# A change to a kernel

A Trainium2 kernel in raw Bass. Each change is traced through the code before it is run; then its result is given, and at the end why.

## The inputs

From the reference program:

~~~python
D_MODEL = 2048
BATCH = 1
SEQ = 256
DEPTH = 2
N_EVEN = (DEPTH + 1) // 2
N_ODD = DEPTH // 2
A_HEAD_DIM = 64
A_HEADS = D_MODEL // 128
A_KV_HEADS = A_HEADS // 8
A_WIDTH = A_HEADS * A_HEAD_DIM
A_KV_WIDTH = A_KV_HEADS * A_HEAD_DIM
WINDOW = 128
A_BLOCK = 128
ROPE_THETA = 10000.0
B_HEAD_DIM = 128
B_HEADS = (D_MODEL // 2) // B_HEAD_DIM
B_WIDTH = B_HEADS * B_HEAD_DIM
B_CHUNK = 16
LB_FLOOR = 1e-30
C_HEAD_DIM = 128
C_HEADS = D_MODEL // C_HEAD_DIM
C_WIDTH = C_HEADS * C_HEAD_DIM
C_BLOCK = 128
EVEN_SPLITS = [A_WIDTH, A_KV_WIDTH, A_KV_WIDTH, A_WIDTH, B_WIDTH, B_WIDTH, B_WIDTH, B_WIDTH]
EVEN_IN = sum(EVEN_SPLITS)
EVEN_MIX = A_WIDTH + B_WIDTH
ODD_IN = 4 * C_WIDTH
EPS = 1e-6
DEPTH_2 = 1
CHUNK = 64
MIX_WIDTH = D_MODEL
SSD_HEAD_DIM = 64
SSD_INNER = MIX_WIDTH // 2
SSD_HEADS = SSD_INNER // SSD_HEAD_DIM
SSD_GROUPS = 2
SSD_STATE = 128
SSD_CONV = 4
SSD_CONV_DIM = SSD_INNER + 2 * SSD_GROUPS * SSD_STATE
FOX_HEAD_DIM = 64
Q_BLOCK = 128
PEER_HEADS = 8
def setup_inputs(seed=0):
    out = dict(first_inputs(seed))
    for name, value in second_inputs(seed + 1).items():
        if name != "x":
            out[name + "_2"] = value
    return out
def setup_inputs(seed=0):
    import zlib
    import numpy as np
    out = dict(_drawn_inputs(seed))
    spreads = {}
    factors = {'q_norm_a': 8.0,
     'k_norm_a': 8.0,
     'sinks_a': 27.459,
     'g_norm_b': 3.469,
     'ln_odd': 2.881,
     'conv_b_2': 2.722,
     'ssd_norm_w_2': 18.788,
     'ln2_w_2': 16.911,
     'lnf_w_2': 7.884,
     'ln1_w_2': 4.268}
    for name, (base, spread) in spreads.items():
        noise = np.random.default_rng([zlib.crc32(name.encode()), seed]).standard_normal(out[name].shape)
        drawn = base * np.exp(spread * noise) if base else spread * noise
        out[name] = __import__('jax').numpy.asarray(drawn.astype(out[name].dtype))
    for name, factor in factors.items():
        out[name] = (out[name] * factor).astype(out[name].dtype)
    return out
~~~

## The kernel

This version passes the check below. Parts that the changes do not touch are left out, as marked.

~~~python
from contextlib import ExitStack
import numpy as np
import concourse.bass as bass
from concourse import mybir
F32 = mybir.dt.float32
F32R = mybir.dt.float32r
U32 = mybir.dt.uint32
BF16 = mybir.dt.bfloat16
ALU = mybir.AluOpType
ACT = mybir.ActivationFunctionType
AX = mybir.AxisListType
P = 128
T = 256
# ... lines 14 to 16 left out
NW = 512
# ... lines 18 to 21 left out
B_HEADS, B_HD = 8, 128
C_HEADS, C_HD = 16, 128
S_HEADS, S_HD, S_STATE = 16, 64, 128
F_HEADS, F_HD = 16, 64
LEVELS = 7
PE_HEADS, PE_KEYS, PE_TOP = 8, 128, 16
PICKS = PE_HEADS * PE_TOP
# ... lines 29 to 40 left out
V_GN = 92
V_ROWS = 93
V_CW = 93
V_COLS = V_CW + 48
# ... lines 45 to 71 left out
A_PREPARE, A_PREPARE_STEPS = 29, 15
# ... lines 73 to 104 left out
class Chain:
    def __init__(self, eng, sem):
        self.eng, self.sem, self.n = eng, sem, 0
    def link(self, ins):
        self.n += 1
        ins.then_inc(self.sem, 1)
        self.eng.wait_ge(self.sem, self.n)
def two_blocks(nc, a, out):
    ctx = ExitStack()
    with ctx:
        def sb(name, shape, dt=F32):
            return ctx.enter_context(nc.sbuf_tensor(name, shape, dt))
        def sem(name):
            return ctx.enter_context(nc.semaphore(name))
        with ExitStack() as layers:
            def layer_sb(name, shape, dt=F32):
                return layers.enter_context(nc.sbuf_tensor(name, shape, dt))
            HH = layer_sb("HH", [P, KT, T], F32R)
            HL = layer_sb("HL", [P, KT, T], F32R)
            WH = layer_sb("WH", [P, 8, NW], F32R)
            WL = layer_sb("WL", [P, 8, NW], F32R)
            RAW = layer_sb("RAW", [P, 4, 2048])
# ... lines 127 to 132 stand in the diff
        ID = sb("ID", [P, P])
        LE = sb("LE", [P, P])
        GT = sb("GT", [P, P])
        ONES = sb("ONES", [P, P])
        NTRI = sb("NTRI", [P, P])
        NONES = sb("NONES", [P, P])
        AMASK = sb("AMASK", [P, 384])
        FMASK = sb("FMASK", [P, 384])
        COLS = sb("COLS", [P, V_COLS])
        ROPE = sb("ROPE", [P, 2, MT, 32])
# ... lines 143 to 148 stand in the diff
            const_in vec_in masks vec_t cols_set x_in lnf_in out_done eps_set act_chain dve_chain pool_chain
            w_full0 w_full1 w_full2 w_full3 wh_done wl_done ws_used tile_free
            n_rstd n_sq n_sum n_x n_t n_h n_l y_ready y_h y_l
# ... lines 152 to 158 stand in the diff
            k_in k_t k_c q_s q_sc tk_iota tk_idx tk_e tk_g ln_in
            u_row0 u_row1 u_row2 u_row3 u_row4 u_row5 v_row0 v_row1 v_row2 v_row3 v_row4 v_row5
            u_dot p_gelu p_coef p_diag v_used o_add
            """.split()
        s = {n: sem(n) for n in names}
        A_QN, A_KN, A_SINK, S_DTB, S_AL, F_FB, S_DSK, S_DSKC = 0, 64, 128, 144, 160, 176, 192, 152
        DSK = SM[:, 0:8]
# ... lines 166 to 185 stand in the diff
        CN = WORK[:, 3456:3840]
# ... lines 187 to 193 stand in the diff
        S_AEX, S_DT, F_TMP, S_TMP = WORK[:, 3712:3728], WORK[:, 3728:3760], WORK[:, 3760:3792], WORK[:, 3792:3824]
        def chan(tile0, kt):
            return BIG[:, tile0 + kt // 4, (kt % 4) * T:(kt % 4 + 1) * T]
# ... lines 197 to 199 left out
        DIAG = WORK[:, 3328:3840].rearrange("p (b t) -> p b t", b=4)
# ... lines 201 to 206 left out
        block = ctx.enter_context(nc.Block())
        @block.sync
        def _(sp):
            def load_tile(r, i, parity, first):
# ... lines 211 to 213 left out
                for j in range(4):
                    if r["base"] > 0 or not first:
                        sp.wait_ge(s["wl_done"], 8 * (t - 1) + 2 * (j + 1))
                    dst = RAW[:, j, :].rearrange("p (k n) -> p k n", k=4)[:, :, 0:r["width"]]
                    c = bass.ds(r["c0"] + i * r["width"], r["width"])
                    sp.dma_start(dst, src[:, 4 * j:4 * j + 4, c]).then_inc(s[f"w_full{j}"], 16)
# ... lines 220 to 239 left out
        def _(pool):
# ... lines 241 to 266 left out
            pool.sem_inc(s["masks"], 1)
            for tile, v in ((ONES, 1.0), (LE, 1.0), (GT, 1.0), (NTRI, -1.0), (NONES, -1.0),
                            (AMASK, 0.0), (FMASK, 0.0)):
                link(pool.memset(tile[:, :], v))
            select(LE[:, :], ALU.is_ge, 0.0, 0, [[1, P]], -1)
            select(GT[:, :], ALU.is_gt, 0.0, 0, [[-1, P]], 1)
            select(NTRI[:, :], ALU.is_ge, 0.0, 0, [[-1, P]], 1)
            select(AMASK[:, 0:P], ALU.is_ge, NEG, 0, [[-1, P]], 1)
            select(AMASK[:, P:2 * P], ALU.is_gt, NEG, 0, [[1, P]], -1)
# ... lines 276 to 282 stand in the diff
                ms = MS[:, l, :].rearrange("p (b s r) -> p b s r", b=nb, s=2)
                select(ms[:, :, 1, :], ALU.is_ge, 0.0, -h, [[-2 * h, nb], [0, h]], 1)
                select(ms[:, :, 1, :], ALU.is_ge, 0.0, h, [[2 * h, nb], [1, h]], -1)
                select(ms[:, :, 0, :], ALU.is_gt, 0.0, 0, [[-2 * h, nb], [-1, h]], 1)
                select(ms[:, :, 0, :], ALU.is_gt, 0.0, h, [[2 * h, nb], [0, h]], -1)
                mk = MK[:, l, :].rearrange("p (b s r) -> p b s r", b=nb, s=2)
# ... lines 289 to 291 left out
            select(MK[:, LEVELS, :], ALU.is_equal, 0.0, 0, [[-1, P]], 1)
# ... lines 293 to 295 left out
            pool.sem_inc(s["masks"], 1)
# ... lines 297 to 305 left out
            for u in range(2 * B_HEADS):
                h, m = u // 2, u % 2
# ... lines 308 to 317 stand in the diff
                    pool.tensor_tensor(KX, ex[:, 7, :], k, ALU.mult).then_inc(s["b_kx"], 1)
            pool.wait_ge(s["y_l"], 16)
# ... lines 320 to 324 left out
            pool.sem_inc(s["c_mask"], 1)
# ... lines 326 to 329 left out
            for i in range(F_HEADS + 2):
                if i < F_HEADS:
# ... lines 332 to 335 left out
                    pool.tensor_scalar(g[:, 0:P], GT[:, :], lf[:, 0, h:h + 1], None, ALU.mult)
                    pool.tensor_scalar(g[:, P:256], ONES[:, :], lf[:, 1, h:h + 1], None, ALU.mult)
                    pool.tensor_scalar(g[:, 256:384], GT[:, :], lf[:, 1, h:h + 1], None, ALU.mult)\
# ... lines 339 to 372 left out
        def _(act):
# ... lines 374 to 376 left out
            def leave(r, i, parity, t):
# ... lines 378 to 381 left out
                for b in range(2):
                    ps = bank[2 * parity + b]
                    if kind == "gate":
                        dst, src = DTF[:, r["dest"], b, :], ps[:, 0:16]
                    elif kind == "tok" or kind in ("chan", "silu", "scaled", "eighth"):
                        w = r["width"]
                        dst = BIG[:, bass.ds(r["dest"] + i, 1), b * 512:b * 512 + w].rearrange("p o n -> p (o n)")
                        src = ps[:, 0:w]
                    if kind == "silu":
                        ins = act.activation(dst, src, ACT.Silu)
                    elif kind == "scaled":
                        ins = act.activation(dst, src, ACT.Copy, scale=float(C_HD) ** -0.5)
                    elif kind == "eighth":
                        ins = act.activation(dst, src, ACT.Copy, scale=float(F_HD) ** -0.5)
                    else:
                        ins = act.activation(dst, src, ACT.Copy)
                ins.then_inc(s["tile_free"], 1)
# ... lines 399 to 445 left out
            def y_high(c, kt=None):
                act.wait_ge(s["y_ready"], c + 1)
                act.activation(HH[:, c % 16 if kt is None else kt, :], YB[:, c % 2, :], ACT.Copy).then_inc(s["y_h"], 1)
            def y_high_eight(c, kt, tiles):
                act.wait_ge(s["y_ready"], c + 8)
                act.activation(HH[:, kt:kt + 8, :], tiles.rearrange("p a (b t) -> p (a b) t", t=T), ACT.Copy)\
                    .then_inc(s["y_h"], 8)
# ... lines 453 to 455 left out
            def a_copy(g):
                act.wait_ge(s["qk_t"], g + 1)
                dst = qT[:, 2 * g:2 * g + 2, :] if g < 4 else kT[:, :, :]
                act.activation(dst, bank[4 + g % 4][:, :].rearrange("p (k t) -> p k t", k=2), ACT.Copy)\
                    .then_inc(s["qk_c"], 1)
            def attend_step(p, i, S, probs, pt, sinks):
# ... lines 462 to 475 left out
                if 2 <= i <= 17:
# ... lines 477 to 480 left out
                    act.activation(pt[:, h % 2, :], bank[6][:, 0:384], ACT.Copy).then_inc(s[p + "ptc"], 1)
# ... lines 482 to 495 left out
            def bounds_step(i):
                if i == 0:
                    act.wait_ge(s["b_vec"], 1)
                    link(act.activation(SM[:, 52:60], SM[:, 44:52], ACT.Exp))
                    act.sem_inc(s["b_vec"], 1)
                else:
                    act.wait_ge(s["b_vec"], 3)
                    link(act.activation(SM[:, 68:76], SM[:, 68:76], ACT.Ln, scale=2.0 ** 64))
                    link(act.activation(SM[:, 76:84], SM[:, 60:68], ACT.Ln, scale=-1.0, bias=SM[:, 23:24]))
                    act.sem_inc(s["b_vec"], 1)
            def gates_step(i):
# ... lines 507 to 509 left out
                if part == 0:
                    act.wait_ge(s["tile_free"], 8 + c)
                    link(act.activation(x, b_f[:, cols], ACT.Abs))
                    link(act.activation(x, x, ACT.Exp, scale=-1.0))
                    act.activation(x, x, ACT.Ln, bias=SM[:, 23:24]).then_inc(s["b_e"], 1)
                elif part == 1:
                    act.wait_ge(s["b_vec"], 6)
                    act.wait_ge(s["b_lsg"], c + 1)
                    for h in range(4 * c, 4 * c + 4):
                        act.activation(b_f[:, h * T:(h + 1) * T], B_TMP[h % 4], ACT.Exp,
                                       bias=SM[:, 76 + h:77 + h]).then_inc(s["b_kin"], 1)
                else:
                    act.wait_ge(s["b_ml"], 4 * (c + 1))
# ... lines 523 to 526 left out
                    act.activation(x, x, ACT.Ln, bias=SM[:, 23:24]).then_inc(s["b_x"], 1)
# ... lines 528 to 538 left out
            def log_decays(u):
                act.wait_ge(s["b_lt"], u + 1)
                if u >= 2:
                    act.wait_ge(s["b_es"], u - 1)
# ... lines 543 to 548 stand in the diff
                if i is not None:
                    bounds_step(i)
                i = step_at(place, B_GATES, 4, 6)
                if i is not None:
                    gates_step(i)
                for n, phase_ in ((1, "even_out"), (2, "odd_out"), (3, "two_out")):
                    if place == 8 * last_tile(phase_) + 7:
                        fetch_ln()
                    t0 = last_tile(phase_) - 3
                    j = step_at(place, 8 * (t0 + 1) + 6, 8, 3)
                    if j is not None:
                        act.wait_ge(s["tile_free"], t0 + j + 1)
                        square_chunk(n, j)
                i = step_at(place, C_FIRST + C_ACT_LAG, 3, C_STEPS)
                if i is not None:
                    stick_step(i)
                if place == A_PREPARE + 4:
# ... lines 566 to 569 left out
                    act.sem_inc(s["aq_ready"], 1)
                if place == A_TURN + ACT_LAG:
# ... lines 572 to 597 left out
            act.activation(COLS[:, 0:V_ROWS], bank[0][:, 0:V_ROWS], ACT.Copy)
            act.activation(COLS[:, V_CW:V_COLS], bank[0][:, V_ROWS:V_ROWS + 48], ACT.Copy).then_inc(s["cols_set"], 1)
# ... lines 600 to 602 left out
            def decays(u):
                act.wait_ge(s["b_es"], u + 1)
                if u == 1:
                    act.wait_ge(s["y_l"], 8)
                if u >= 2:
                    act.wait_ge(s["b_qe"], u - 1)
                    act.wait_ge(s["b_ke"], u - 1)
                    act.wait_ge(s["b_kx"], u // 2)
                for b in range(2):
                    ins = act.activation(B_EX[u % 2][:, 512 * b:512 * (b + 1)], bank[b][:, :], ACT.Exp)
                ins.then_inc(s["b_ex"], 1)
            def head_square(h):
                act.wait_ge(s["b_ov"], h + 1)
                if h >= 1:
                    act.wait_ge(s["b_ss"], h)
                act.activation(BSQ, bank[5 + 2 * (h % 2)][:, 0:T], ACT.Square).then_inc(s["b_sq"], 1)
            def head_rms(h):
                act.wait_ge(s["b_ss"], h + 1)
                if h >= 1:
# ... lines 622 to 646 stand in the diff
            norm_high(1)
            phase("odd_in")
            for g in range(4):
                act.wait_ge(s["y_ready"], 16 + 4 * (g + 1))
                act.activation(HH[:, 4 * g:4 * g + 4, :], BIG[:, g, :].rearrange("p (b t) -> p b t", t=T), ACT.Copy)\
                    .then_inc(s["y_h"], 4)
            phase("odd_out")
            act.wait_ge(s["tile_free"], last_tile("odd_out") + 1)
# ... lines 655 to 660 left out
            act.wait_ge(s["masks"], 2)
            act.wait_ge(s["s_a"], 1)
            def after(h):
# ... lines 664 to 666 left out
                act.activation(g[:, 0:P], GT[:, :], ACT.Copy, scale=acol[:, 0, h:h + 1])
                act.activation(g[:, P:256], ONES[:, :], ACT.Copy, scale=acol[:, 1, h:h + 1])
                act.activation(g[:, 256:384], GT[:, :], ACT.Copy, scale=acol[:, 1, h:h + 1]).then_inc(s["s_ag"], 1)
# ... lines 670 to 693 left out
            for g in range(2):
                act.wait_ge(s["y_ready"], 44 + 4 * g)
# ... lines 696 to 698 left out
            act.wait_ge(s["tile_free"], last_tile("two_out") + 1)
# ... lines 700 to 703 left out
            for g in range(4):
                act.wait_ge(s["k_t"], g + 1)
                act.activation(kTp[:, g * 512:(g + 1) * 512], bank[4 + g][:, :], ACT.Copy).then_inc(s["k_c"], 1)
            SC = BIG[:, 8:12, :].rearrange("p a b -> p (a b)")
            for g in range(8):
                act.wait_ge(s["q_s"], g + 1)
                act.activation(SC[:, g * 512:(g + 1) * 512], bank[g % 4][:, :], ACT.Copy).then_inc(s["q_sc"], 1)
# ... lines 711 to 745 left out
        def _(dve):
# ... lines 747 to 749 left out
            def leave(r, i, parity, t):
# ... lines 751 to 753 left out
                for m in range(MT):
                    x = XR[:, m, bass.ds(r["c0"] + i * NW, NW)]
                    ins = dve.tensor_tensor(x, x, bank[2 * parity + m][:, :], ALU.add)
                ins.then_inc(s["tile_free"], 1)
# ... lines 758 to 800 left out
            def y_wait(c):
                if c >= 2:
                    dve.wait_ge(s["y_l"], c - 1)
            def y_low(c, kt=None):
                kt = c % 16 if kt is None else kt
                dve.wait_ge(s["y_h"], c + 1)
                dve.tensor_tensor(HL[:, kt, :], YB[:, c % 2, :], HH[:, kt, :].bitcast(F32),
                                  ALU.subtract).then_inc(s["y_l"], 1)
# ... lines 809 to 825 left out
                    dve.wait_ge(s["tile_free"], 3)
# ... lines 827 to 909 left out
                    dve.sem_inc(s["b_vec"], 1)
# ... lines 911 to 918 left out
                    dve.sem_inc(s["b_vec"], 1)
# ... lines 920 to 923 left out
                    dve.sem_inc(s["b_vec"], 2)
            def gates_step(i):
# ... lines 926 to 928 left out
                if part == 0:
                    dve.wait_ge(s["b_e"], c + 1)
                    link(dve.scalar_tensor_tensor(x, f, 0.0, x, ALU.min, ALU.subtract))
                    for h in range(4):
                        hs = slice(h * T, (h + 1) * T)
                        ins = dve.tensor_tensor(B_TMP[h], x[:, hs], f[:, hs], ALU.subtract)
# ... lines 935 to 943 left out
                else:
                    dve.wait_ge(s["b_x"], c + 1)
                    for h in range(4):
                        xh = x[:, h * T:(h + 1) * T]
                        dve.tensor_tensor(xh, xh, B_TMP[h], ALU.add).then_inc(s["b_logf"], 1)
                    dve.wait_ge(s["b_logf"], 4 * (c + 1))
# ... lines 950 to 953 left out
            def stick_step(i):
                if i < C_HEADS:
# ... lines 956 to 962 left out
                    dve.scalar_tensor_tensor(sp_, bank[4 + h % 2][:, 0:384], 0.0, C_T[:, h % 2, :], ALU.max,
                                             ALU.add).then_inc(s["c_sp"], 1)
# ... lines 965 to 972 left out
                if i >= 3:
                    h = i - 3
                    dve.wait_ge(s["c_pv"], h + 1)
                    dve.tensor_copy(chan(0, h), bank[6 + h % 2][:, 0:T]).then_inc(s["c_out"], 1)
            def c_gate(g):
                dve.wait_ge(s["tile_free"], ODD_TILE + 13 + g)
                dve.wait_ge(s["c_out"], 4 * (g + 1))
                dve.tensor_tensor(BIG[:, g, :], BIG[:, g, :], BIG[:, 12 + g, :], ALU.mult).then_inc(s["y_ready"], 4)
# ... lines 981 to 986 left out
            def convolve(k):
# ... lines 988 to 991 left out
                for back in (1, 2, 3):
                    ins = dve.scalar_tensor_tensor(y[:, back:T], x[:, 0:T - back], tap(3 - back), y[:, back:T],
# ... lines 994 to 996 left out
                    else:
                        ins.then_inc(s["s_conv"], 1)
            def beside(place):
# ... lines 1000 to 1020 left out
                if place == F_GATE:
                    dve.wait_ge(s["tile_free"], TWO_TILE + 3)
                    link(dve.tensor_tensor(f_lf.rearrange(two, m=2), DTF[:, 1, :, :], per_head(F_FB), ALU.add))
                    dve.tensor_scalar(f_lf, f_lf, -1.0, None, ALU.mult).then_inc(s["f_v"], 1)
                if place == F_GATE + 4:
                    dve.wait_ge(s["f_e"], 1)
                    link(dve.scalar_tensor_tensor(f_lf, f_lf, 0.0, F_TMP, ALU.max, ALU.add))
                    dve.tensor_scalar(f_lf, f_lf, -1.0, None, ALU.mult).then_inc(s["f_lf"], 1)
                if place == S_GATE:
                    dve.wait_ge(s["tile_free"], TWO_TILE + 8)
                    dve.tensor_tensor(s_dt.rearrange(two, m=2), DTF[:, 0, :, :], per_head(S_DTB), ALU.add)\
                        .then_inc(s["s_dt"], 1)
                if place == S_GATE + 4:
                    dve.wait_ge(s["s_e"], 1)
                    link(dve.scalar_tensor_tensor(S_DT, s_dt, 0.0, S_TMP, ALU.max, ALU.add))
                    link(dve.tensor_scalar(S_AEX, S_AEX, -1.0, None, ALU.mult))
                    dve.tensor_tensor(s_dt.rearrange(two, m=2), S_DT.rearrange(two, m=2),
                                      S_AEX.unsqueeze(1).broadcast_to([P, 2, 16]), ALU.mult).then_inc(s["s_a"], 1)
                k = step_at(place, S_CONV, 1, 12)
                if k is not None:
                    dve.wait_ge(s["tile_free"], TWO_TILE + 9 + k // 4)
                    convolve(k)
            link(dve.memset(SM[:, 22:23], EPS))
# ... lines 1044 to 1087 stand in the diff
            c_gate(3)
            def c_low(g):
                dve.wait_ge(s["y_h"], 16 + 4 * (g + 1))
                dve.tensor_tensor(HL[:, 4 * g:4 * g + 4, :], BIG[:, g, :].rearrange("p (b t) -> p b t", t=T),
                                  HH[:, 4 * g:4 * g + 4, :].bitcast(F32), ALU.subtract).then_inc(s["y_l"], 4)
# ... lines 1093 to 1097 left out
            dve.wait_ge(s["tile_free"], last_tile("two_in") + 1)
            DT = S_DT
            XD = BIG[:, 14:16, :].rearrange("p a b -> p (a b)").rearrange("p (m h d) -> p m h d", m=2, h=16)
            for g in range(4):
                m, hh = g // 2, g % 2
                dve.wait_ge(s["s_xt"], g + 1)
                dve.tensor_tensor(XD[:, m, 8 * hh:8 * hh + 8, :],
                                  bank[g % 2][:, :].rearrange("p (h d) -> p h d", h=8),
                                  DT[:, 16 * m + 8 * hh:16 * m + 8 * hh + 8].unsqueeze(2).broadcast_to([P, 8, 64]),
                                  ALU.mult).then_inc(s["s_xd"], 1)
            CB = WORK[:, 2688:3456].rearrange("p (g c) -> p g c", g=2)
            for g in range(2):
                dve.wait_ge(s["s_cb"], g + 1)
                dve.tensor_tensor(CB[:, g, 0:P], bank[2 + g][:, 0:P], LE[:, :], ALU.mult)
# ... lines 1112 to 1118 left out
            dve.wait_ge(s["masks"], 2)
# ... lines 1120 to 1136 left out
            def ssd_low(g):
                dve.wait_ge(s["y_h"], 44 + 4 * g)
                dve.tensor_tensor(HL[:, 4 * g:4 * g + 4, :], BIG[:, g, :].rearrange("p (b t) -> p b t", t=T),
                                  HH[:, 4 * g:4 * g + 4, :].bitcast(F32), ALU.subtract).then_inc(s["y_l"], 4)
            for g in range(2):
                dve.wait_ge(s["s_rs"], g + 1)
                for j in range(4 * g, 4 * g + 4):
                    z = ZS[:, j * T:(j + 1) * T]
                    dve.scalar_tensor_tensor(z, z, COLS[:, V_SSDN + j:V_SSDN + j + 1], S_RS[g],
                                             ALU.mult, ALU.mult).then_inc(s["y_ready"], 1)
# ... lines 1147 to 1258 left out
        def _(pe):
            def mm(dst, lhsT, rhs, start, stop):
                return pe.matmul(dst, lhsT, rhs, start=start, stop=stop, skip_group_check=True)
            inputs = {"even_in": ("n_l", 0), "even_out": ("y_l", 0), "odd_in": ("n_l", 16), "odd_out": ("y_l", 16),
                      "two_in": ("n_l", 32), "two_out": ("y_l", 40), "peer_q": ("n_l", 48)}
            def tile(r, i, parity, first):
# ... lines 1265 to 1267 left out
                for sub in range(8):
                    beside(8 * t + sub)
                    if sub == 0 and (r["base"] >= 2 or i >= 2):
                        pe.wait_ge(s["tile_free"], t - 1)
# ... lines 1272 to 1275 left out
                    for kk in range(2):
# ... lines 1277 to 1279 left out
                        if toks:
                            for m in range(MT):
                                ms = slice(m * P, (m + 1) * P)
                                dst = bank[2 * parity + m][:, 0:w]
                                mm(dst, HH[:, kt, ms], WH[:, sl, 0:w], kt == 0, False)
                                mm(dst, HL[:, kt, ms], WH[:, sl, 0:w], False, False)
                                ins = mm(dst, HH[:, kt, ms], WL[:, sl, 0:w], False, last)
                        else:
                            for c in range(4):
                                cs = slice(c * P, (c + 1) * P)
                                dst = bank[2 * parity + c // 2][:, (c % 2) * T:(c % 2 + 1) * T]
                                mm(dst, WH[:, sl, cs], HH[:, kt, :], kt == 0 and c % 2 == 0, False)
                                mm(dst, WH[:, sl, cs], HL[:, kt, :], False, False)
                                ins = mm(dst, WL[:, sl, cs], HH[:, kt, :], False, last)
                    ins.then_inc(s["ws_used"], 1)
            xn = BIG[:, 0:4, :].rearrange("p (m a) b -> p m (a b)", m=2)
            def norm_t(n):
                for g in range(8):
# ... lines 1298 to 1301 left out
                    for kk in range(2):
                        for m in range(MT):
                            c0 = (2 * g + kk) * P
                            ins = pe.transpose(bank[4 + g % 4][:, kk * T + m * P:kk * T + (m + 1) * P],
# ... lines 1306 to 1309 left out
                pe.wait_ge(s["tile_free"], last_tile(name) + 1)
# ... lines 1311 to 1315 left out
            def a_turn(g):
                if g == 4:
                    pe.wait_ge(s["qk_c"], 1)
                for kk in range(2):
                    for m in range(MT):
# ... lines 1321 to 1326 left out
                        ins = pe.transpose(bank[4 + g % 4][:, kk * T + m * P:kk * T + (m + 1) * P], src, ID[:, :])
                ins.then_inc(s["qk_t"], 1)
            def attend_step(p, i, score, probs, pt, value, c0):
# ... lines 1330 to 1334 left out
                if 2 <= i <= 17:
# ... lines 1336 to 1339 left out
                    for b in range(3):
                        ins = pe.transpose(bank[6][:, b * P:(b + 1) * P], probs[:, h % 2, b * P:(b + 1) * P],
                                           ID[:, :])
                    ins.then_inc(s[p + "pt"], 1)
                if i >= 3:
# ... lines 1345 to 1347 left out
                    if h % 2 == 0 and j >= 1:
                        pe.wait_ge(s["y_ready"], c0 + j)
# ... lines 1350 to 1367 left out
                    pe.wait_ge(s["tile_free"], TWO_TILE + 5)
# ... lines 1369 to 1376 left out
                    pe.wait_ge(s["tile_free"], TWO_TILE + 6 + h // 8)
# ... lines 1378 to 1381 left out
            def stick_step(i):
                if i < C_HEADS:
                    h = i
                    ps = bank[4 + h % 2]
                    q, k = chan(0, h), chan(4, h)
                    if h == 0:
                        pe.wait_ge(s["tile_free"], ODD_TILE + 8)
# ... lines 1389 to 1399 left out
                if i >= 3:
# ... lines 1401 to 1403 left out
                        pe.wait_ge(s["tile_free"], ODD_TILE + 9 + h // 4)
# ... lines 1405 to 1407 left out
                    w = C_W[:, h % 2, :]
                    mm(o[:, 0:T], c_value(h, 0), w[:, 0:T], True, False)
# ... lines 1410 to 1417 stand in the diff
                if place == B_TURN:
                    pe.wait_ge(s["a_soft"], A_HEADS)
                    pe.wait_ge(s["b_logf"], B_HEADS)
                    log_decays(0)
                i = step_at(place, C_FIRST, 3, C_STEPS)
                if i is not None:
                    stick_step(i)
                if place == A_TURN:
                    pe.wait_ge(s["masks"], 2)
# ... lines 1427 to 1429 left out
                if place == A_TURN + 1:
                    a_turn(4)
                i = step_at(place, A_FIRST, 2, ATTEND_STEPS)
                if i is not None:
                    attend_step("a_", i, a_score, A_PROBS, A_PT, a_value, 0)
                i = step_at(place, F_FIRST, 2, ATTEND_STEPS)
                if i is not None:
                    attend_step("f_", i, f_score, F_PROBS, F_PT, f_value, 32)
            pe.wait_ge(s["masks"], 1)
            pe.wait_ge(s["vec_in"], 16 * N_VEC)
            pe.transpose(bank[0][:, 0:V_ROWS], WORK[0:V_ROWS, 0:P], ID[0:V_ROWS, 0:V_ROWS])
            pe.transpose(bank[0][:, V_ROWS:V_ROWS + 48], WORK[0:48, P:2 * P], ID[0:48, 0:48]).then_inc(s["vec_t"], 1)
# ... lines 1442 to 1467 stand in the diff
                    mm(o[:, ts], v0, CX, False, True).then_inc(s["b_ov"], 1)
            def products(u):
                h, m = u // 2, u % 2
                ts = slice(m * P, (m + 1) * P)
# ... lines 1472 to 1478 stand in the diff
                        ins = mm(dst, B_KE[m][:, l * P:(l + 1) * P], qe[:, l, :], True, True)
                    else:
                        ins = mm(dst, chan(7, h)[:, ts], chan(5, h)[:, ts], True, True)
                ins.then_inc(s["b_att"], 1)
                if m == 1:
                    pe.wait_ge(s["b_kx"], h + 1)
                    if h >= 1:
                        pe.wait_ge(s["b_cx"], h)
                    mm(bank[6][:, 0:P], KX, qe[:, 7, :], True, True).then_inc(s["b_cross"], 1)
            def square_sums(h):
                pe.wait_ge(s["b_sq"], h + 1)
# ... lines 1490 to 1506 stand in the diff
            phase("odd_out")
            norm_t(2)
# ... lines 1509 to 1511 left out
            for g in range(4):
# ... lines 1513 to 1515 left out
                for j in range(4):
                    k = 4 * hh + j
                    ins = pe.transpose(bank[g % 2][:, j * P:(j + 1) * P],
                                       XBC[:, k * T + m * P:k * T + (m + 1) * P], ID[:, :])
                ins.then_inc(s["s_xt"], 1)
# ... lines 1521 to 1528 left out
            def group_sums(g):
                pe.wait_ge(s["s_sq"], g + 1)
                for j in range(4):
                    ins = mm(bank[6 + g][:, 0:T], ONES[:, :], S_SQ[g][:, j * T:(j + 1) * T], j == 0, j == 3)
                ins.then_inc(s["s_ss"], 1)
            for i in range(S_HEADS + 1):
                if i == 14:
                    group_sums(0)
                if i < S_HEADS:
# ... lines 1538 to 1546 left out
                    mm(ps[:, T:384], g[:, T:384], LE[:, :], False, True).then_inc(s["s_seg"], 1)
# ... lines 1548 to 1563 left out
            for g in range(4):
                for j in range(4):
                    ins = pe.transpose(bank[4 + g][:, j * P:(j + 1) * P], keys[:, 4 * g + j, :], ID[:, :])
                ins.then_inc(s["k_t"], 1)
            pe.wait_ge(s["k_c"], 4)
            for g in range(8):
# ... lines 1570 to 1572 left out
                for j in range(4):
                    f = 4 * (g % 4) + j
                    ins = mm(bank[g % 4][:, j * P:(j + 1) * P], chan(0, f)[:, m * P:(m + 1) * P], kTp[:, f, :],
                             True, True)
                ins.then_inc(s["q_s"], 1)
            for n in range(N_PICKS):
# ... lines 1579 to 1584 left out
                for j in range(4):
                    ins = mm(bank[j], DIAG[:, n % 4, :], VROW[:, b, j * NW:(j + 1) * NW], pick == 0, pick == PICKS - 1)
                ins.then_inc(s["v_used"], 1)
# ... lines 1588 to 1612 left out
~~~

## The check

Each version is built for the chip and then run in the instruction-level simulator with its race detector on. The run must end, and the outputs must be finite and agree with the reference within bounds. A version can fail by a data race, a semaphore race, a deadlock, NaN or inf, wrong values, a read of memory that it has not written, or a refusal by the build. The simulator fills memory that was never written with NaN and refuses most reads of bytes that still belong to an earlier tile. The race detector takes semaphore waits and drains, with what follows from them, as order. Queue order serves between TensorE's matmuls and transposes, except in the row-tile case below; on another engine it does not order a compute instruction's write after an earlier compute instruction's read, whatever the distance. It also counts as data races, when nothing orders them, two engines on one PSUM bank and 32-partition quadrant, reads included; two matmuls from different row tiles of one tiling mode into one bank and quadrant; and two Pool instructions in which different Q7 cores both read or both write the same 16 partitions, the cores being counted from each operand's start partition. A wait on an engine's compute instruction covers its earlier compute instructions. Most reads of SBUF or PSUM bytes last written under another tensor's name are refused, padding included.

## Change 1, to the kernel above

~~~diff
--- before.py
+++ after.py
@@ -127,6 +127,17 @@
         UROW = sb("UROW", [P, ROWS_EACH, D])
         VROW = sb("VROW", [P, ROWS_EACH, D])
         XR = sb("XR", [P, MT, D])
+        with ExitStack() as rounded:
+            def rounded_sb(name, n, dt=F32R):
+                return rounded.enter_context(nc.sbuf_tensor(name, [P, n], dt))
+            rounded_sb("BEFORE_LFL1", 4 * 1024 + 896, F32)
+            LFL1 = rounded_sb("LFL1", P)
+            rounded_sb("BEFORE_MSR", 8 * 1024, F32)
+            MSR = rounded_sb("MSR", 1280)
+            rounded_sb("BEFORE_LFT", 1024, F32)
+            LFT2 = rounded_sb("LFT2", 2 * P)
+            rounded_sb("BEFORE_LFL0", 512 + 2944, F32)
+            LFL0 = rounded_sb("LFL0", P)
         BIG = sb("BIG", [P, 16, 1024])
         WORK = sb("WORK", [P, 4096])
         YB = sb("YB", [P, 2, T])
@@ -143,6 +154,8 @@
         BC = sb("BC", [P, 208])
         SM = sb("SM", [P, 160])
         DTF = sb("DTF", [P, 2, MT, 16])
+        BX = sb("BX", [P, 256])
+        AMB = sb("AMB", [P, 512])
         banks = ctx.enter_context(nc.psum_tensor("bank", [P, 8 * 512], F32))
         bank = [banks[:, 512 * i:512 * (i + 1)] for i in range(8)]
         names = """
@@ -152,7 +165,7 @@
             aq_ready qk_t qk_c
             a_score a_soft a_exp a_rcp a_pn a_pt a_ptc a_pv
             f_score f_soft f_exp f_rcp f_pn f_pt f_ptc f_pv f_lg f_lf f_v f_e
-            b_vec b_e b_lsg b_kin b_x b_logf b_ml b_lt b_lf b_es b_ex b_qe b_ke b_att b_am b_sum b_cross b_cx b_kx b_lev b_ov
+            b_vec b_e b_lsg b_kin b_x b_logf b_ml b_lt b_lf b_ll b_ms b_es b_ex b_qe b_ke b_att b_msk b_am b_cross b_cx b_kx b_lev b_ov
             b_sq b_ss b_rs
             c_mask c_z c_exp c_sp c_e c_min c_w c_pv c_out
             s_dt s_e s_a s_conv s_xbc s_xt s_xd s_cb s_cbm s_ag s_seg s_ex s_l s_y s_yg s_sq s_ss s_lnrs s_rs
@@ -166,20 +179,21 @@
         bq, bf, bi, bg = BIG[:, 5:7, :], BIG[:, 7:9, :], BIG[:, 9:11, :], BIG[:, 11:13, :]
         even_spare = BIG[:, 13:16, :].rearrange("p a b -> p (a b)")
         MS = even_spare[:, 0:LEVELS * P].rearrange("p (l i) -> p l i", l=LEVELS)
-        MK = even_spare[:, 896:896 + 1024].rearrange("p (l i) -> p l i", l=8)
-        KX = even_spare[:, 1920:2048]
-        CX = even_spare[:, 2048:2176]
-        LFT = even_spare[:, 2176:2432].rearrange("p (b c) -> p b c", b=2)
-        BSQ = even_spare[:, 2432:2688]
-        BRS = even_spare[:, 2688:2944]
+        MK = even_spare[:, 1280:1280 + 1024].rearrange("p (l i) -> p l i", l=8)
+        KX, CX = BX[:, 0:P], BX[:, P:2 * P]
+        LFT = LFT2[:, :].rearrange("p (b c) -> p b c", b=2)
+        BSQ = even_spare[:, 2560:2816]
+        BRS = even_spare[:, 2816:3072]
         B_LOGF = BIG[:, 0:2, :].rearrange("p a b -> p (a b)")
         B_TMP = [YB[:, 0, :], YB[:, 1, :], BIG[:, 2, 256:512], BIG[:, 2, 768:1024]]
         b_f = bf.rearrange("p a b -> p (a b)")
         B_SQUARES = BIG[:, 4, 0:512]
-        B_SUM = BIG[:, 2, 256:512].rearrange("p (b i) -> p b i", b=2)
         levels = "p (l i) -> p l i"
         B_EX = [WORK[:, 0:1024], BIG[:, 3, :]]
-        B_KE = [WORK[:, 2048:3072], BIG[:, 4, :]]
+        B_KE = [WORK[:, 2048:2944], BIG[:, 4, 0:896]]
+        LFL = [LFL0[:, :], LFL1[:, :]]
+        B_QE = [WORK[:, 1024:2048], BIG[:, 2, :]]
+        B_AM = [WORK[:, 3072:3584], WORK[:, 3584:4096]]
         S_SQ = [BIG[:, 7, :], BIG[:, 8, :]]
         S_RS = [WORK[:, 3456:3712], WORK[:, 3824:4080]]
         CM = WORK[:, 3072:3456]
@@ -187,7 +201,7 @@
         def two_slots(view):
             return view.rearrange("p (b c) -> p b c", b=2)
         A_S, A_PROBS, A_PT = (two_slots(WORK[:, 2560:3328]), two_slots(WORK[:, 3328:4096]),
-                              two_slots(even_spare[:, 1920:2688]))
+                              two_slots(even_spare[:, 2304:3072]))
         F_S, F_PROBS, F_PT = (two_slots(WORK[:, 768:1536]), two_slots(WORK[:, 1536:2304]),
                               two_slots(WORK[:, 2304:3072]))
         C_T, C_SP, C_W = (two_slots(WORK[:, 0:768]), two_slots(WORK[:, 768:1536]), two_slots(WORK[:, 1536:2304]))
@@ -276,7 +290,7 @@
             select(AMASK[:, 2 * P:3 * P], ALU.is_ge, NEG, 0, [[-1, P]], 1)
             select(FMASK[:, 0:P], ALU.is_ge, NEG, 0, [[-1, P]], 1)
             select(FMASK[:, 2 * P:3 * P], ALU.is_ge, NEG, 0, [[-1, P]], 1)
-            link(pool.memset(even_spare[:, 0:1920], 1.0))
+            link(pool.memset(even_spare[:, 0:2304], 1.0))
             for l in range(LEVELS):
                 h = 1 << l
                 nb = P // (2 * h)
@@ -308,10 +322,10 @@
                 pool.wait_ge(s["b_ex"], u + 1)
                 if u >= 2:
                     pool.wait_ge(s["b_att"], u - 1)
-                ex, ke = B_EX[u % 2].rearrange(levels, l=8), B_KE[u % 2].rearrange(levels, l=8)
+                ex, ke = B_EX[u % 2].rearrange(levels, l=8), B_KE[u % 2].rearrange(levels, l=LEVELS)
                 k = chan(7, h)[:, m * P:(m + 1) * P]
-                kk = k.unsqueeze(1).broadcast_to([P, 8, P])
-                pool.tensor_tensor(ke, ex, kk, ALU.mult).then_inc(s["b_ke"], 1)
+                kk = k.unsqueeze(1).broadcast_to([P, LEVELS, P])
+                pool.tensor_tensor(ke, ex[:, 0:LEVELS, :], kk, ALU.mult).then_inc(s["b_ke"], 1)
                 if m == 0:
                     if h >= 1:
                         pool.wait_ge(s["b_cross"], h)
@@ -543,6 +557,13 @@
                 act.activation(LFT[:, u % 2, :], bank[4][:, (u % 2) * P:(u % 2 + 1) * P], ACT.Copy)\
                     .then_inc(s["b_lf"], 1)
             def beside(place):
+                if place == A_PREPARE:
+                    act.wait_ge(s["masks"], 2)
+                    act.activation(MSR[:, 1024:1152], MS[:, 6, :], ACT.Copy).then_inc(s["b_ms"], 1)
+                    act.activation(MSR[:, 896:1024], GT[:, :], ACT.Copy).then_inc(s["b_ms"], 1)
+                    act.activation(MSR[:, 1152:1280], LE[:, :], ACT.Copy).then_inc(s["b_ms"], 1)
+                    act.wait_ge(s["b_ms"], 1)
+                    act.activation(MSR[:, 0:896], MS.rearrange("p l i -> p (l i)"), ACT.Copy).then_inc(s["b_ms"], 1)
                 if place == B_TURN + 2:
                     log_decays(0)
                 i = step_at(place, B_BOUNDS + 1, 2, 2)
@@ -622,25 +643,28 @@
                     act.wait_ge(s["y_ready"], 8 + h)
                 link(act.activation(BRS, bank[5 + 2 * (h % 2)][:, T:2 * T], ACT.Ln, bias=SM[:, 22:23], scale=1.0 / B_HD))
                 act.activation(BRS, BRS, ACT.Exp, scale=-0.5).then_inc(s["b_rs"], 1)
-            for i in range(2 * B_HEADS + 6):
+            def cross(h):
+                act.wait_ge(s["b_cross"], h + 1)
+                if h >= 1:
+                    act.wait_ge(s["b_ov"], h)
+                act.activation(CX, bank[6][:, 0:P], ACT.Copy).then_inc(s["b_cx"], 1)
+            log_decays(1)
+            decays(0)
+            y_high_eight(0, 0, BIG[:, 3:5, :])
+            for i in range(2 * B_HEADS + 4):
+                head = (i - 3) // 2
+                if i >= 3 and i % 2 == 1 and head < B_HEADS:
+                    head_square(head)
+                if i + 2 < 2 * B_HEADS:
+                    log_decays(i + 2)
                 if i + 1 < 2 * B_HEADS:
-                    log_decays(i + 1)
-                if i < 2 * B_HEADS:
-                    decays(i)
-                if i == 0:
-                    y_high_eight(0, 0, BIG[:, 3:5, :])
-                if i >= 2 and i % 2 == 0 and i - 2 < 2 * B_HEADS:
-                    h = (i - 2) // 2
-                    act.wait_ge(s["b_cross"], h + 1)
-                    if h >= 1:
-                        act.wait_ge(s["b_ov"], h)
-                    act.activation(CX, bank[6][:, 0:P], ACT.Copy).then_inc(s["b_cx"], 1)
-                if i >= 7 and i % 2 == 1:
-                    y_high(8 + (i - 7) // 2)
-                if i >= 4 and i % 2 == 0 and i < 2 * B_HEADS + 4:
-                    head_square((i - 4) // 2)
-                if i >= 5 and i % 2 == 1 and i < 2 * B_HEADS + 5:
-                    head_rms((i - 5) // 2)
+                    decays(i + 1)
+                if i % 2 == 1 and i < 2 * B_HEADS:
+                    cross(i // 2)
+                if i >= 3 and i % 2 == 1 and head < B_HEADS:
+                    head_rms(head)
+                if i >= 4 and i % 2 == 0:
+                    y_high(8 + (i - 4) // 2)
             phase("even_out")
             act.wait_ge(s["tile_free"], last_tile("even_out") + 1)
             rms_rest(1)
@@ -1044,44 +1068,55 @@
             dve.memset(SM[:, 23:24], 1.0).then_inc(s["eps_set"], 1)
             norm_low(0)
             phase("even_in")
+            def decays_low(u):
+                dve.wait_ge(s["b_lf"], u + 1)
+                dve.tensor_tensor(LFL[u % 2], bank[4][:, (u % 2) * P:(u % 2 + 1) * P], LFT[:, u % 2, :].bitcast(F32),
+                                  ALU.subtract).then_inc(s["b_ll"], 1)
+            def query(u):
+                h, m = u // 2, u % 2
+                dve.wait_ge(s["b_ex"], u + 1)
+                if u >= 2:
+                    dve.wait_ge(s["b_att"], u - 1)
+                    if m == 1:
+                        dve.wait_ge(s["b_cross"], h)
+                qq = chan(5, h)[:, m * P:(m + 1) * P].unsqueeze(1).broadcast_to([P, 8, P])
+                dve.tensor_tensor(B_QE[m].rearrange(levels, l=8), B_EX[m].rearrange(levels, l=8), qq, ALU.mult)\
+                    .then_inc(s["b_qe"], 1)
+            def masked(u):
+                dve.wait_ge(s["b_att"], u + 1)
+                if u >= 1:
+                    dve.wait_ge(s["b_am"], u)
+                if u >= 2:
+                    dve.wait_ge(s["b_lev"], u - 1)
+                am = B_AM[u % 2]
+                dve.tensor_tensor(am, bank[2], MK[:, 0:4, :].rearrange("p l i -> p (l i)"), ALU.mult)
+                dve.tensor_tensor(AMB[:, :], bank[3], MK[:, 4:8, :].rearrange("p l i -> p (l i)"), ALU.mult)\
+                    .then_inc(s["b_msk"], 1)
+                dve.wait_ge(s["b_msk"], u + 1)
+                dve.tensor_tensor(am, am, AMB[:, :], ALU.add).then_inc(s["b_am"], 1)
+            def normed(h):
+                c = 8 + h
+                dve.wait_ge(s["b_rs"], h + 1)
+                y_wait(c)
+                y = YB[:, c % 2, :]
+                link(dve.scalar_tensor_tensor(y, bank[5 + 2 * (h % 2)][:, 0:T], COLS[:, V_GN:V_GN + 1], BRS,
+                                              ALU.mult, ALU.mult))
+                dve.tensor_tensor(y, y, chan(11, h), ALU.mult).then_inc(s["y_ready"], 1)
+            decays_low(0)
             y_low_eight(0, 0, BIG[:, 3:5, :])
-            qe = WORK[:, 1024:2048].rearrange("p (l i) -> p l i", l=8)
-            am = WORK[:, 3072:4096]
-            for i in range(1, 2 * B_HEADS + 5):
-                if 0 <= i - 2 < 2 * B_HEADS:
-                    u = i - 2
-                    dve.wait_ge(s["b_att"], u + 1)
-                    if u >= 1:
-                        dve.wait_ge(s["b_sum"], u)
-                    if u >= 2:
-                        dve.wait_ge(s["b_lev"], u - 1)
-                    for b in range(2):
-                        link(dve.tensor_tensor(am[:, 512 * b:512 * (b + 1)], bank[2 + b][:, :],
-                                               MK[:, 4 * b:4 * b + 4, :].rearrange("p l i -> p (l i)"), ALU.mult))
-                    dve.sem_inc(s["b_am"], 1)
-                if i - 1 < 2 * B_HEADS:
-                    u = i - 1
-                    h, m = u // 2, u % 2
-                    dve.wait_ge(s["b_ex"], u + 1)
-                    if m == 0 and h >= 1:
-                        dve.wait_ge(s["b_cross"], h)
-                    qq = chan(5, h)[:, m * P:(m + 1) * P].unsqueeze(1).broadcast_to([P, 8, P])
-                    dve.tensor_tensor(qe, B_EX[u % 2].rearrange(levels, l=8), qq, ALU.mult).then_inc(s["b_qe"], 1)
-                if 0 <= i - 2 < 2 * B_HEADS:
-                    dve.tensor_reduce(B_SUM[:, i % 2, :], am.rearrange("p (l i) -> p i l", l=8), AX.X, ALU.add)\
-                        .then_inc(s["b_sum"], 1)
-                if i >= 6 and i % 2 == 0:
-                    h = (i - 6) // 2
-                    c = 8 + h
-                    if h >= 1:
-                        y_low(c - 1)
-                    dve.wait_ge(s["b_rs"], h + 1)
-                    y_wait(c)
-                    y = YB[:, c % 2, :]
-                    link(dve.scalar_tensor_tensor(y, bank[5 + 2 * (h % 2)][:, 0:T], COLS[:, V_GN:V_GN + 1], BRS,
-                                                  ALU.mult, ALU.mult))
-                    dve.tensor_tensor(y, y, chan(11, h), ALU.mult).then_inc(s["y_ready"], 1)
-            y_low(15)
+            decays_low(1)
+            query(0)
+            for i in range(2 * B_HEADS + 4):
+                if i + 2 < 2 * B_HEADS:
+                    decays_low(i + 2)
+                if i + 1 < 2 * B_HEADS:
+                    query(i + 1)
+                if i < 2 * B_HEADS:
+                    masked(i)
+                if i >= 3 and i % 2 == 1 and (i - 3) // 2 < B_HEADS:
+                    normed((i - 3) // 2)
+                if i >= 4 and i % 2 == 0:
+                    y_low(8 + (i - 4) // 2)
             phase("even_out")
             norm_low(1)
             phase("odd_in")
@@ -1410,8 +1445,8 @@
                     mm(o[:, P:T], c_value(h, 1), w[:, T:384], False, True).then_inc(s["c_pv"], 1)
             def log_decays(u):
                 h, m = u // 2, u % 2
-                if u >= 1:
-                    pe.wait_ge(s["b_lf"], u)
+                if u >= 2:
+                    pe.wait_ge(s["b_ll"], u - 1)
                 pe.transpose(bank[4][:, m * P:(m + 1) * P], B_LOGF[:, h * T + m * P:h * T + (m + 1) * P], ID[:, :])\
                     .then_inc(s["b_lt"], 1)
             def beside(place):
@@ -1442,26 +1477,33 @@
             pe.wait_ge(s["cols_set"], 1)
             norm_t(0)
             phase("even_in")
-            msf = MS.rearrange("p l i -> p (l i)")
-            qe = WORK[:, 1024:2048].rearrange("p (l i) -> p l i", l=8)
             def level_sums(u):
                 m = u % 2
-                pe.wait_ge(s["b_lf"], u + 1)
+                if u == 0:
+                    pe.wait_ge(s["b_ms"], 4)
+                pe.wait_ge(s["b_ll"], u + 1)
                 if u >= 1:
                     pe.wait_ge(s["b_ex"], u)
-                mm(bank[0][:, :], LFT[:, m, :], msf[:, 0:512], True, True)
-                mm(bank[1][:, 0:384], LFT[:, m, :], msf[:, 512:896], True, True)
-                mm(bank[1][:, 384:512], LFT[:, m, :], (GT if m == 0 else LE)[:, :], True, True)\
-                    .then_inc(s["b_es"], 1)
+                if m == 0:
+                    ends = MSR[:, 512:1024]
+                else:
+                    ends = MSR[:, 512:1536 - 256].rearrange("p (a b) -> p a b", b=256)[:, 0:3:2, :]
+                mm(bank[0], LFT[:, m, :], MSR[:, 0:512], True, False)
+                mm(bank[0], LFL[m], MSR[:, 0:512], False, True)
+                dst = bank[1] if m == 0 else bank[1].rearrange("p (a b) -> p a b", b=256)
+                mm(dst, LFT[:, m, :], ends, True, False)
+                mm(dst, LFL[m], ends, False, True).then_inc(s["b_es"], 1)
             def values(u):
                 h, m = u // 2, u % 2
                 ts = slice(m * P, (m + 1) * P)
                 o = bank[5 + 2 * (h % 2)]
-                pe.wait_ge(s["b_sum"], u + 1)
+                pe.wait_ge(s["b_am"], u + 1)
                 if m == 0 and h >= 2:
                     pe.wait_ge(s["y_ready"], 8 + h - 1)
                 v = BIG[:, 9 + h // 4, m * 512 + (h % 4) * P:m * 512 + (h % 4 + 1) * P]
-                mm(o[:, ts], v, B_SUM[:, m, :], True, m == 0).then_inc(s["b_lev"], 1)
+                for j in range(4):
+                    ins = mm(o[:, ts], v, B_AM[m][:, j * P:(j + 1) * P], j == 0, m == 0 and j == 3)
+                ins.then_inc(s["b_lev"], 1)
                 if m == 1:
                     pe.wait_ge(s["b_cx"], h + 1)
                     v0 = BIG[:, 9 + h // 4, (h % 4) * P:(h % 4 + 1) * P]
@@ -1472,7 +1514,8 @@
                 pe.wait_ge(s["b_qe"], u + 1)
                 pe.wait_ge(s["b_ke"], u + 1)
                 if u >= 1:
-                    pe.wait_ge(s["b_am"], u)
+                    pe.wait_ge(s["b_msk"], u)
+                qe = B_QE[m].rearrange(levels, l=8)
                 for l in range(8):
                     dst = bank[2 + l // 4][:, (l % 4) * P:(l % 4 + 1) * P]
                     if l < LEVELS:
@@ -1490,17 +1533,19 @@
                 if h >= 1:
                     pe.wait_ge(s["b_rs"], h)
                 mm(bank[5 + 2 * (h % 2)][:, T:2 * T], ONES[:, :], BSQ, True, True).then_inc(s["b_ss"], 1)
-            for i in range(2 * B_HEADS + 4):
+            log_decays(1)
+            level_sums(0)
+            for i in range(2 * B_HEADS + 2):
+                if i + 2 < 2 * B_HEADS:
+                    log_decays(i + 2)
+                if i + 1 < 2 * B_HEADS:
+                    level_sums(i + 1)
                 if i < 2 * B_HEADS:
-                    level_sums(i)
-                if i + 1 < 2 * B_HEADS:
-                    log_decays(i + 1)
+                    products(i)
+                if i >= 3 and i % 2 == 1:
+                    square_sums((i - 3) // 2)
                 if 0 <= i - 1 < 2 * B_HEADS:
-                    products(i - 1)
-                if 0 <= i - 2 < 2 * B_HEADS:
-                    values(i - 2)
-                if i >= 4 and i % 2 == 0:
-                    square_sums((i - 4) // 2)
+                    values(i - 1)
             phase("even_out")
             norm_t(1)
             phase("odd_in")
~~~

### Trace

1. The diff, in order.
 - Aliases of BIG/WORK in F32R: LFL1, MSR, LFT2, LFL0.
 - New SBUF: BX (256) and AMB (512).
 - Semaphores: b_ll, b_ms, b_msk added; b_sum gone.
 - Views: MK to even_spare 1280:2304, KX/CX to BX, LFT to LFT2, BSQ/BRS moved, B_KE cut to 896, B_QE and B_AM doubled, A_PT to 2304:3072.
 - Pool: memset widened to 2304, `ke` over 7 levels.
 - ACT: MSR copies at A_PREPARE; head loop reordered.
 - DVE: decays_low, query, masked, normed; loop reordered.
 - PE: `log_decays` waits on b_ll only from u = 2; level_sums uses high and low parts; values does four matmuls; loop reordered.

2. Where do the aliases fall? After XR, offsets in floats: LFL1 at 4992 = BIG[:, 4, 896:1024]. MSR at 5120 + 8192 = 13312 = even_spare 0:1280. LFT2 at 14592 + 1024 = 15616 = even_spare 2304:2560. LFL0 at 15872 + 3456 = 19328 = WORK 2944:3072. The `with` closes before BIG is allocated, so these bytes coincide. B_KE ends at 2944 and at 896, just short of each LFL; MK starts where MSR ends. The layout is consistent.

3. Space, in bytes per partition. Layers: 16384 × 4 + 32768 = 98304. UROW and VROW, with six row slots each as the u_row and v_row names suggest, are 98304. XR 16384, BIG 65536, WORK 16384, YB 2048, six P×P masks 3072, AMASK and FMASK 3072, COLS 564, ROPE 512, BC 832, SM 640, DTF 256, BX 1024, AMB 2048. The sum is 98304 (the u_row/v_row pair, if placed after layers is released) + 112372 = 210676. The Trainium skill's SBUF page gives about 208 KiB usable, 212992. It fits with about 2,100 to spare, padding aside.

4. MSR. ACT waits `masks` 2, then copies MS level 6 to 1024:1152, GT to 896:1024, LE to 1152:1280. Then `act.wait_ge(s["b_ms"], 1)` orders the read of MS 768:896 before the in-place copy over 0:896. PE waits b_ms 4. For m = 0, `ends` = 512:1024: levels 4, 5, 6, then GT. For m = 1, the view is three blocks of 256 from 512, blocks 0 and 2: 512:768 (levels 4, 5) and 1024:1280 (level 6, LE). Both are 512 wide and correct, written under MSR before being read.

5. Accumulation. bank[0] gets a start matmul and an adding one, and bank[1] likewise. In `values`, `j == 0` starts each ts half; for m = 1 the start clears the bits of the first half too, but that half is complete, and CX adds onto ts only. LFT + LFL sums high and low parts. Values are sound.

6. `masked`: am is written from bank 2 and AMB from bank 3, the wait on b_msk u+1 covers both, then the add. The next AMB write waits b_am u. B_AM[u % 2] waits b_lev u-1. PE's products(u) waits b_msk u before rewriting banks 2 and 3. This closes.

7. Bank 4 now has three users: PE transposes into it, ACT copies the high part, DVE's `decays_low` reads `bank[4][:, (u % 2) * P:...]`. The half alternates, the bank does not. Old PE: `if u >= 1: pe.wait_ge(s["b_lf"], u)`, so the transpose of u came after the only read of u-1. New PE: `if u >= 2: pe.wait_ge(s["b_ll"], u - 1)`. Does anything else order the readers of u-1?

8. First trip. After phase("even_in") PE issues `log_decays(1)` with no wait, writing bank 4 columns 128:256. DVE after its own phase issues `decays_low(0)`: wait b_lf 1, then read bank 4 columns 0:128. b_lf 1 comes from ACT at B_TURN + 2, before that. PE waits b_ll 1 only later, in level_sums(0). Nothing orders write and read in either direction.

9. Second trip. PE at i = 0 issues `log_decays(2)`, waiting b_ll 1, after level_sums(0), which also waited b_ll 1. Readers of u = 1 are ACT's log_decays(1) (b_lt 2) and DVE's decays_low(1) (b_lf 2). Neither is implied by b_ll 1. So the PE write to columns 0:128 meets reads of columns 128:256 in the same bank, all quadrants.

10. Middle trip, i = 6: PE `log_decays(8)` waits b_ll 7, covering decays_low(6). Before it stands level_sums(6) and products(5). decays_low(7) needs b_ll 8, which PE waits only in level_sums(7), after log_decays(8). The same gap repeats. Last trip, i = 13: log_decays(15) waits b_ll 14; the DVE read of u = 14 is open. ACT's copy of u+1 beside DVE's read of u is a further pair, since ACT's log_decays waits b_lt and b_es u-1, not b_ll.

11. The Trainium skill's PSUM page says two engines on one bank and 32-partition quadrant collide even at disjoint columns, reads included. The halves of bank 4 therefore give no protection.

12. LFL1 beside its DVE neighbour: `y_low_eight(0, 0, BIG[:, 3:5, :])` reads BIG 3:5, which holds BIG[:, 4, 896:1024]. `decays_low(1)` then writes LFL1, the same bytes, waiting only b_lf 2. That count flows from ACT log_decays(1) and PE log_decays(1), neither after y_l 8; ACT's wait on y_l 8 stands in decays(1), later. The helper's body is left out, so a wait inside it cannot be excluded. As printed, a DVE write after a DVE read has only queue order, which does not serve.

13. Other overlays. B_QE[1] = BIG 2: query(1) waits b_ex 2, which follows PE work and the gate steps. LFT writes wait b_es u-1, which also follows b_ll u-1, so DVE's read of LFT is done. KX is guarded by b_cross, CX by b_ov. No deadlock shows: level_sums(0) needs b_ll 1, fed by ACT and DVE without anything from PE beyond log_decays(0).

14. Weighing: the arithmetic and progress look right, but bank 4 is shared by PE, ACT and DVE without order from log_decays(1) onward, a gap present in the wait graph on every schedule. The LFL1 overwrite is a second, likely race. The race detector should report the first of these before any value is compared.

Verdict before the run: it fails with a data race (chance of passing: 4 in 100).

### Result

The version failed with a data race.

~~~text
PsumBankConflict: PSUM bank conflict (core 0): PE WRITE(bank) and the earlier DVE READ(bank) both use PSUM bank 4, partitions 0-31, and nothing orders them: the earlier instruction is DVE instruction #310 and engine PE is only synchronized with DVE instructions through #309.
Prior Instruction I-6726 : DVE TensorTensor wait:S[b_lf]>=1 out=[dt.float32r@LFL0_set:[[128, 128], [1, 128]]] in=[dt.float32@bank_set+2048:[[4096, 128], [1, 128]], dt.float32@LFT2_set:[[256, 128], [1, 128]]] op=AluOpType.subtract  update:S[b_ll]++1
Current Instruction I-12296 :  PE Matmult wait:S[tile_free]>=13 out=[dt.float32@bank_set+2176:[[4096, 128], [1, 128]]] in=[dt.float32@ID_set:[[128, 128], [1, 128]], dt.float32@BIG_set+128:[[16384, 128], [1, 128]]] start_tensor_calc=True stop_tensor_calc=True is_transpose=True tile_size=(128, 128) tile_position=(0, 0)  update:S[b_lt]++1
~~~

## Trying a fix

Steps 7 to 9 of the trace found this fault. The current instruction is `log_decays(1)` on PE, writing `bank[4]` columns 128:256 (+2176); the earlier one is `decays_low(0)`, DVE #310, reading +2048, with PE synchronized only through #309. Step 12's overwrite of LFL1 likely stands too, and is mended as well.

~~~diff
--- before.py
+++ after.py
@@ -1105,4 +1105,5 @@
             decays_low(0)
             y_low_eight(0, 0, BIG[:, 3:5, :])
+            dve.wait_ge(s["y_l"], 8)
             decays_low(1)
             query(0)
@@ -1446,6 +1447,6 @@
             def log_decays(u):
                 h, m = u // 2, u % 2
-                if u >= 2:
-                    pe.wait_ge(s["b_ll"], u - 1)
+                if u >= 1:
+                    pe.wait_ge(s["b_ll"], u)
                 pe.transpose(bank[4][:, m * P:(m + 1) * P], B_LOGF[:, h * T + m * P:h * T + (m + 1) * P], ID[:, :])\
                     .then_inc(s["b_lt"], 1)
~~~

Each transpose now follows the last DVE read of bank 4, and through `b_lf` the ACT read; ACT's next copy follows that transpose by `b_lt`. `level_sums(i + 1)` already needs the same `b_ll` count right after `log_decays(i + 2)`, so no cycle appears. The `y_l` wait stands after its likely producer, `y_low_eight`, whose body is left out. A hidden race elsewhere in the reordered loops, or values outside the bounds, remains the main risk. Chance of passing: 77 in 100.

The patched version passed the check.

The run confirms that the order now given suffices; the patched version was not run on a chip. The wait on `b_ll` u cures the bank fault, and gives up the overlap of a transpose with the previous low-part read. The added `y_l` 8 wait is more than the message called for: it guesses at the left-out body of `y_low_eight` and was not tested alone.

## Why change 1 failed

Before the change, ACT's copy was the only printed reader of the log-decay transpose, and `if u >= 1: pe.wait_ge(s["b_lf"], u)` covered it, so the column halves never had to protect anything. Two accesses by different engines to one bank and 32-partition quadrant must be ordered, whichever columns each touches; here the next write has to follow the previous unit's last reader.

The rule is in the check's text. The Trainium skill's PSUM page agrees: such a collision raises `PSUM_COLLISION`, and the reader mostly gets wrong data. A chip would be harmed whenever the two accesses overlap in time (not run).

The trace in hindsight. Steps 7 and 8 decided it: alternating halves of one bank, and `log_decays(1)` "with no wait". The recounts in steps 9 and 10 hold: `log_decays(8)` waits `b_ll` 7, and `decays_low(7)` raises it to 8. The ACT and DVE read pair of step 10 is closed by the same wait, because ACT's copy follows a transpose that waited for the earlier DVE read.

Step 14's "second, likely race" over LFL1 is left unsettled, as step 12 allowed. No run shows it. The failing run stopped at the bank, and the patched version carries an added wait there, so its pass does not tell whether the left-out body of `y_low_eight` already ordered the two. Step 3 rests on a guess, "six row slots each", for `ROWS_EACH`; the build did accept the space.

To carry over. When a change adds a second engine as reader of a PSUM bank filled in alternating column halves, check that all accesses by different engines to one 32-partition quadrant of it are ordered, reads against reads included. Here the next write must wait for the previous unit's last reader, because a wait one unit looser protects the columns but not the bank.
